# Transformer block: gated recurrence, softmax attention and routed experts with accumulated output

A Trainium2 kernel in Tile, and a series of changes to it. Each change is traced through the code, then its result is given.

The kernel runs a gated recurrence, attention, an output projection with a router, and a mixture of 32 experts, and it splits float32 operands into a high and a low part so that several matmuls form one accurate product. In `moe` the list `seq` holds the blocks of all experts: a full block has 128 rows, and the last block of an expert with an odd `CAPS` has 64. For each block `gather` fetches token rows, `rows` transposes and splits them, `gate_up` and `down` run the matmuls in PSUM, and an accumulating indirect DMA adds the result to `a["out"]`. A 64-row block keeps its high part in columns 0 to 63 of a tile and its low part in columns 64 to 127, so that one stationary operand carries both. Weight pieces are staged by `pump`, split by `split_next` and paced by `ahead`; semaphores are generated from the recorded accesses to tiles and tensors.

## The inputs

The reference program's inputs, by name, type and shape:

~~~text
x: float32 [1, 2048, 1024]
c: float32 [1, 1024]
ctx: float32 [1, 256, 1024]
c_ctx: float32 [1024]
w_mod: float32 [1, 1024, 6144]
b_mod: float32 [1, 6144]
norm1_w: float32 [1, 1024]
w_in: float32 [1, 1024, 2560]
w_s: float32 [1, 4, 128, 128]
b_s: float32 [1, 4, 128]
q_norm_w: float32 [1, 64]
k_norm_w: float32 [1, 64]
hgrn_lb_logits: float32 [1, 2, 256]
hgrn_norm_w: float32 [1, 64]
w_out: float32 [1, 1024, 1024]
norm2_w: float32 [1, 1024]
w_grp: float32 [1, 1024, 4]
b_grp: float32 [1, 4]
w_exp: float32 [1, 1024, 32]
b_exp: float32 [1, 32]
w1: float32 [1, 32, 1024, 512]
w3: float32 [1, 32, 1024, 512]
w2: float32 [1, 32, 512, 1024]
~~~

## The kernel

This version passes the check below. Parts that the changes do not touch are left out, as marked.

~~~python
import math
from contextlib import ExitStack
import numpy as np
import concourse.bass as bass
import concourse.tile as tile
from concourse import mybir
from concourse._compat import with_exitstack
F32 = mybir.dt.float32
F32R = mybir.dt.float32r
F16 = mybir.dt.float16
I32 = mybir.dt.int32
U8 = mybir.dt.uint8
AF = mybir.ActivationFunctionType
OP = mybir.AluOpType
AX = mybir.AxisListType
PSUM = bass.MemoryType.PSUM
DRAM = bass.MemoryType.DRAM
P = 128
D = 1024
KT = D // P
CTX = 256
SEQ = 2048
NT = (CTX + SEQ) // P
NC = CTX // P
EPS = 1e-6
ENGINES = {getattr(mybir.EngineType, e) for e in ("PE", "Activation", "DVE", "Pool")}
LV = 7
E_ = 32
UP = 4096.0
CAP = 2560
CAPS = [6] + [5] * 3 + [4] * 3 + [3] * 4 + [2] * 10 + [1] * 11
# ... lines 32 to 42 left out
    def __init__(self):
        self.q = []
    def add(self, n, fn):
        self.q.append([n, fn])
    def tick(self, n=1):
        for e in self.q:
            e[0] -= n
        due = [e for e in self.q if e[0] <= 0]
        self.q = [e for e in self.q if e[0] > 0]
        for _, fn in due:
            fn()
    def flush(self):
        while self.q:
            self.tick()
class Kern:
    def __init__(self, tc, a, scr):
        self.tc, self.nc, self.a, self.scr = tc, tc.nc, a, scr
    def split(self, hi, lo, src, hi_eng=None):
        nc = self.nc
        if hi_eng is None:
            nc.scalar.activation(hi, src, AF.Copy)
        else:
            hi_eng.tensor_copy(hi, src)
        nc.vector.tensor_tensor(lo, src, hi, op=OP.subtract)
    def mm3(self, out, l, r, start, stop):
        mm = self.nc.tensor.matmul
        mm(out, l[0], r[0], start=start, stop=False)
        mm(out, l[0], r[1], start=False, stop=False)
        mm(out, l[1], r[0], start=False, stop=stop)
    def mod(self):
        nc, tc, a, per = self.nc, self.tc, self.a, self.per
        self.mod_d = self.scr("mod_d", [2, 6 * D])
        self.A = per.tile([P, 2, KT], F32, name="A")
        self.B = per.tile([P, 2, KT], F32, name="B")
        n1 = per.tile([P, KT], F32, name="n1")
        with tc.tile_pool(name="modp", bufs=1, side="right", reuse_waits="tile") as wp:
# ... lines 79 to 81 left out
            ps = self.ps.tile([P, 4, P], F32, name="mod_t", tag=self.mod_tag[0], bufs=self.mod_tag[1])
# ... lines 83 to 89 left out
    def mod_gen(self, wp, tag, bufs, r):
        nc, a = self.nc, self.a
        ms = self.ms = wp.tile([P, 512], F32, name="ms", bufs=1)
# ... lines 93 to 95 left out
        def gemv(hf, w):
            sc = self.sc[:, 2 * k:2 * k + 32]
            for j in range(2):
                q = 2 * hf + j
                nc.tensor.matmul(ps[32 * q:32 * q + 32, :], sc, w[:, j * 512:(j + 1) * 512],
                                 start=(k == 0 or r > 0), stop=(k == KT - 1 or r > 0), tile_position=(0, 32 * q))
        def add(ps):
            nc.vector.tensor_tensor(ms, ps, ms, op=OP.add)
        for k in range(KT):
            if k == 0 and not r:
                ps = self.ps.tile([P, 512], F32, name="mod_ps", tag=self.mod_tag[0], bufs=self.mod_tag[1])
            for hf in range(2):
                w = wp.tile([P, 1024], F32, name="wm", tag=tag, bufs=bufs)
# ... lines 109 to 114 left out
            if r:
                yield
                ps = self.ps.tile([P, 512], F32, name="mod_ps", tag=self.mod_tag[0], bufs=self.mod_tag[1])
# ... lines 118 to 128 left out
    def rms_tok(self, i, pool, tag="xtok"):
        nc = self.nc
        xt = pool.tile([P, D], F32, name="xtok", tag=tag, bufs=self.XB if tag == "xtok" else 2)
        nc.sync.dma_start(xt, self.a["x_tok"][i * P:(i + 1) * P, :])
        return lambda: nc.scalar.activation(xt, xt, AF.Square, accum_out=self.ss[:, i:i + 1])
    def powm(self, out, ssum, n):
        nc = self.nc
        nc.gpsimd.tensor_scalar(out, ssum, 1.0 / n, EPS, op0=OP.mult, op1=OP.add)
        nc.gpsimd.tensor_tensor(out, out, self.mhalf.to_broadcast(list(out.shape)), op=OP.pow)
    def rbc(self, t0, n, pool):
        nc = self.nc
        R = pool.tile([P, n], F32, name="R", bufs=2)
        ps = self.ps.tile([P, 512], F32, name="ps_r", tag="pt", bufs=2)
# ... lines 142 to 146 left out
    XB, LP, UL = 3, 21, 7
    def h_gen(self, c, pool, hp, first):
        nc = self.nc
        m = 1 if c == 0 else 0
        hi = hp.tile([P, 2, KT, P], F32R, name="h_hi", bufs=2)
        lo = hp.tile([P, 2, KT, P], F32R, name="h_lo", bufs=2)
        yield hi, lo
        xs = []
        for s in range(2):
            xt = hp.tile([P, KT, P], F32, name="xT", tag="xtok", bufs=self.XB)
            nc.sync.dma_start(xt, self.a["xT"][2 * c + s])
            xs.append(xt)
        R = self.rbc(c * 256, 256, pool)
# ... lines 160 to 166 left out
        for s, xt in enumerate(xs):
            for k in range(KT):
                A, B = self.A[:, m, k:k + 1], self.B[:, m, k:k + 1]
# ... lines 170 to 181 left out
    def load_w(self, c0, cols, k0, ks, hi, lo, st, tag, bufs):
        nc = self.nc
        src = self.a["w_in"].rearrange("(k p) c -> p k c", p=P)
        w = st.tile([P, ks, cols], F32, name="wst", tag=tag, bufs=bufs)
        nc.sync.dma_start(w, src[:, k0:k0 + ks, c0:c0 + cols])
        def split(n=2 if ks * cols > 1024 else 1):
            for i in range(n):
                s, d = (slice(o + i * ks // n, o + (i + 1) * ks // n) for o in (0, k0))
                self.split(hi[:, d], lo[:, d], w[:, s])
                yield
        return split()
    def hgrn1(self):
# ... lines 194 to 199 left out
        with ExitStack() as es:
            cst = es.enter_context(tc.tile_pool(name="s1ac", bufs=1, reuse_waits="tile"))
            pool = es.enter_context(tc.tile_pool(name="s1a", bufs=2, reuse_waits="tile"))
            hp = es.enter_context(tc.tile_pool(name="s1ah", bufs=2, reuse_waits="tile"))
            self.mod_tag = "pj", 4
            cc = cst.tile([P, KT, 2], F32, name="cc")
# ... lines 206 to 210 left out
            lb = cst.tile([P, 4], F32, name="lb")
            olb = cst.tile([P, 4], F32, name="olb")
            lt = cst.tile([P, 4], F32, name="lt")
# ... lines 214 to 220 left out
            msk = cst.tile([P, LV, P], U8, name="msk")
            self.kz = [cst.tile([P, 4, 256], F32, name=f"kz{l}") for l in range(LV)]
            n = NT // 2
            H, X = {}, {}
            seq = list(range(1, n)) + [0]
            def hs(c, first=False):
                if first:
                    sq = [self.rms_tok(2 * c + i, pool, t) for i, t in enumerate(("F", "Ku"))]
# ... lines 229 to 244 left out
            wc = wcs.enter_context(tc.tile_pool(name="wC", bufs=1, side="right", reuse_waits="tile"))
            wv = [wc.tile([P, KT, 512], F32R, name="wv" + x) for x in "hl"]
            wq = [wc.tile([P, KT, 256], F32R, name="wq" + x) for x in "hl"]
            wz = [wc.tile([P, KT, 512], F32R, name="wz" + x) for x in "hl"]
# ... lines 249 to 253 left out
            mf = pool.tile([P, LV, P], F32, name="mf", tag="Ku")
# ... lines 255 to 261 left out
            def rest():
                for g in sp[2:]:
                    yield from g
                nc.vector.tensor_copy(msk, mf)
                yield
                for i in range(0, KT, 2):
                    yield from self.load_w(768, 512, i, 2, *wv, hp, "xtok", self.XB)
            def levels(*cs):
                for c in cs:
                    yield from self.hgrn_levels(c, pool, X.pop(c))
            def hs_last():
                yield from hs(seq[-1])
                self.hlast = H[seq[-1]]
# ... lines 275 to 286 left out
            def second_first():
                self.open_w()
                self.first = []
                for i in range(2):
                    p = self.ps.tile([P, self.W2["k"][1]], F32, name="p2k", tag="pj", bufs=4)
# ... lines 292 to 299 left out
    def stage_w(self, pool, hp):
# ... lines 301 to 303 left out
        def load(nm, k0, ks, pool, tag, bufs):
            c0, cols = self.W2[nm]
            w = pool.tile([P, ks, cols], F32, name="wst", tag=tag, bufs=bufs)
            self.nc.sync.dma_start(w, src[:, k0:k0 + ks, c0:c0 + cols])
            n = 1024 // cols
            for k in range(0, ks, n):
                self.wst.append((nm, k0 + k, n, w[:, k:k + n]))
# ... lines 311 to 317 left out
    def open_w(self):
        self.was = ExitStack()
        wp = self.was.enter_context(self.tc.tile_pool(name="wA", bufs=1, side="right", reuse_waits="tile"))
        for m, (c0, cols) in self.W2.items():
            self.wA[m] = [wp.tile([P, KT, cols], F32R, name="w" + m + x) for x in "hl"]
# ... lines 323 to 332 left out
    def proj2(self, p, h, nm):
        for k in range(KT):
            self.mm3(p, [x[:, k] for x in h], [x[:, k] for x in self.wA[nm]], k == 0, k == KT - 1)
            if k % 2:
                yield
    def hgrn_proj(self, c, pool, H, X):
# ... lines 339 to 342 left out
        def proj_cm(out, w, m):
            out = out.rearrange("p (s t) -> p s t", s=2)
            for k in range(KT):
                self.mm3(out, [x[:, k, m * P:(m + 1) * P] for x in w], [x[:, :, k] for x in h],
                         k == 0, k == KT - 1)
                if k % 2:
                    yield
        F = pool.tile([P, 4, 256], F32, name="F")
        Ku = pool.tile([P, 4, 256], F32, name="Ku")
        V = pool.tile([P, 2, 256], F32, name="V")
        X[c] = x = dict(F=F, K=Ku, V=V)
        L = Later()
        def step(g):
            for _ in g:
                L.tick()
                yield
        def gates(g, pz):
            gs = slice(2 * g, 2 * g + 2)
            def act():
                nc.scalar.activation(F[:, gs], pz, AF.Sigmoid)
                nc.scalar.activation(Ku[:, gs], pz, AF.Sigmoid, scale=-1.0)
            def scale():
                for i in (2 * g, 2 * g + 1):
                    nc.gpsimd.tensor_scalar(F[:, i], F[:, i], olb[:, i:i + 1], lb[:, i:i + 1],
                                            op0=OP.mult, op1=OP.add)
                    nc.gpsimd.tensor_scalar(Ku[:, i], Ku[:, i], olb[:, i:i + 1], None, op0=OP.mult)
            L.add(1, act)
            L.add(4, scale)
        for g in range(2):
            pz = ps.tile([P, 2, 256], F32, name="pz", tag="pj", bufs=4)
# ... lines 373 to 375 left out
        if not ctx:
            pq = ps.tile([P, 2, 256], F32, name="pq", tag="pj", bufs=4)
            for m in range(2):
                yield from step(proj_cm(pq[:, m], wq, m))
            sq = pool.tile([P, 2, 256], F32, name="sq", tag="t2k")
            Qu = pool.tile([P, 4, 256], F32, name="Qu", bufs=1)
            Q = x["Q"] = pool.tile([P, 4, 256], F32, name="Q")
            def silu():
                for y in range(2):
                    for z in range(2):
                        nc.vector.tensor_tensor(Qu[64 * z:64 * z + 64, y::2], pq[64 * y:64 * y + 64],
                                                sq[64 * y:64 * y + 64], op=OP.mult)
# ... lines 388 to 390 left out
            x["A"] = [pool.tile([P, 4, P], F32, name="Asc", bufs=4) for _ in range(2)]
        def diag(i):
            s = slice(i * P, (i + 1) * P)
            pa = ps.tile([P, 4, P], F32, name="pa", bufs=2)
            for hd in range(4):
                nc.tensor.matmul(pa[:, hd], Ku[:, hd, s], Qu[:, hd, s], start=True, stop=True)
            L.add(2, lambda: nc.vector.tensor_tensor(x["A"][i], pa, self.ident[:, None, :].to_broadcast([P, 4, P]),
                                                     op=OP.mult))
        def values(i, pv):
            def act():
                nc.scalar.activation(V[:, i], pv[:, :256], AF.Copy)
                if not ctx:
                    sg = pool.tile([P, 256], F32, name="sgg", tag="t1k")
                    nc.scalar.activation(sg, pv[:, 256:], AF.Sigmoid)
                    def gate():
                        nc.vector.tensor_tensor(sg, sg, pv[:, 256:], op=OP.mult)
                        nc.sync.dma_start(self.g_d[(2 * c - 2 + i) * P:(2 * c - 1 + i) * P], sg)
                    L.add(2, gate)
            L.add(1, act)
        for i in range(2):
            n = 256 if ctx else 512
            pv = ps.tile([P, 512], F32, name="pv", tag="pj", bufs=4)
# ... lines 413 to 421 left out
    def hgrn_levels(self, c, pool, X):
# ... lines 423 to 425 left out
        F, K, V = X["F"], X["K"], X["V"]
        Q, As = X.get("Q"), X.get("A")
        lo, up = slice(0, 64), slice(64, 128)
        T = [F.rearrange("p h t -> p (h t)")]
        pair = lambda y, b: y.rearrange("p h (n s b) -> p (h n) s b", s=2, b=b)
        def keys(l):
# ... lines 432 to 441 left out
            T2 = pool.tile([P, nb], F32, name=f"T{l}", bufs=1)
            nc.vector.tensor_tensor(T2, t[:, :, 0], t[:, :, 1], op=OP.mult)
            T.append(T2)
        def scores(l):
            pas = []
            for i in range(2):
                s = slice(i * P, (i + 1) * P)
                pa = ps.tile([P, 4, P], F32, name="pa", bufs=2)
# ... lines 450 to 453 left out
        def queries(l):
            b = 1 << l
            q, t = pair(Q, b), T[l].rearrange("p (n s) -> p n s", s=2)
            nb = t.shape[1]
            nc.gpsimd.tensor_tensor(q[lo, :, 1], q[lo, :, 1], t[lo, :, 0, None].to_broadcast([64, nb, b]), op=OP.mult)
            nc.vector.tensor_tensor(q[up, :, 0], q[up, :, 0], t[up, :, 1, None].to_broadcast([64, nb, b]), op=OP.mult)
# ... lines 460 to 478 left out
        for i in range(2):
            nc.vector.tensor_copy(self.Ta[:, 2 * c + i], T[LV].rearrange("p (h i) -> p i h", i=2)[:, i])
            pk = ps.tile([P, 4, P], F32, name="pk", tag="pt", bufs=2)
# ... lines 482 to 485 left out
        for pk in pks:
            Kt = pool.tile([P, 4, P], F32, name="Kt", tag="t2k")
# ... lines 488 to 490 left out
        for i in range(2):
            pu = ps.tile([P, 2, 4, 64], F32, name="pu", tag="pt", bufs=2)
# ... lines 493 to 499 left out
        for i, pu in enumerate(pus):
            j = 2 * c + i
            u = pool.tile([P, 256], F32, name="u", tag="t1k")
# ... lines 503 to 505 left out
            if not ctx:
                oi = pool.tile([P, 256], F32, name="oi", tag="t1k")
# ... lines 508 to 510 left out
    def hgrn2(self, pool):
        nc, ps, a = self.nc, self.ps, self.a
        U = pool.tile([P, NT + 1, 4, 64], F32, name="U", bufs=1)
        tmp = pool.tile([P, 4, 64], F32, name="stmp", bufs=1)
# ... lines 515 to 518 left out
        hn = pool.tile([P, 64], F32, name="hn", bufs=1)
# ... lines 520 to 522 left out
        def step(s, dst, src, j):
            t = self.Ta[s, j, :, None].to_broadcast([64, 4, 64])
            nc.vector.tensor_tensor(tmp[s], U[s, src], t, op=OP.mult)
            nc.vector.tensor_tensor(U[s, dst], tmp[s], U[s, dst], op=OP.add)
# ... lines 527 to 535 left out
        O = {}
        def front(n):
            rows = slice(n * P, (n + 1) * P)
            q = pool.tile([P, 4, P], F32, name="qcl")
            nc.sync.dma_start(q, self.QC_d[:, :, rows])
            o = pool.tile([P, 4, 64], F32, name="ol")
            nc.sync.dma_start(o, self.oi_d[rows].rearrange("p (h d) -> p h d", h=4))
            g = pool.tile([P, 4, 64], F32, name="gl2")
# ... lines 544 to 548 left out
            po = ps.tile([P, 4, 64], F32, name="po", tag="pa", bufs=2)
# ... lines 550 to 552 left out
            sq = pool.tile([P, 4, 64], F32, name="osq", bufs=1)
# ... lines 554 to 556 left out
            r = pool.tile([P, 4], F32, name="orr")
# ... lines 558 to 564 left out
        def gate(n):
            o, g, r = O[n]
            nc.vector.tensor_tensor(o, g, r[:, :, None].to_broadcast([P, 4, 64]), op=OP.mult)
        def put(n):
            self.put_yT(O.pop(n)[0].rearrange("p h d -> p (h d)"), 6, n, pool)
# ... lines 570 to 575 left out
    def second(self):
# ... lines 577 to 579 left out
        self.k2 = kp.tile([P, 2, NT, P], F32R, name="k2")
        self.VV = kp.tile([P, NT, 4, 64], F32R, name="VV")
        self.V16 = kp.tile([P, NT, 2, 64], F16, name="V16")
        with ExitStack() as es:
            cst = es.enter_context(tc.tile_pool(name="s1bc", bufs=1, reuse_waits="tile"))
            mk = lambda n: es.enter_context(tc.tile_pool(name=n, bufs=2, reuse_waits="tile"))
            pool, hp, midp, fp, endp = (mk("s1b" + x) for x in "thmfe")
            pool.tile([P, 90], F32, name="pad", bufs=1)
# ... lines 588 to 591 left out
            F, H, S, Q, KX, M = {}, {}, {}, {}, {}, {}
            def load(i):
                hf = fp.tile([P, KT, P], F32, name="hf", bufs=2)
                nc.sync.dma_start(hf, self.h_d[i])
                cs = endp.tile([P, 2, 64], F32, name="csn", bufs=2)
                for m, v in enumerate((a["cos"], a["sin"])):
                    nc.sync.dma_start(cs[:, m], v[(i - NC) * P:(i - NC + 1) * P])
                F[i] = hf, cs
            for i in order[NC:NC + 2]:
                load(i)
            ws = cst.tile([P, 4, P], F32, name="ws")
            nc.sync.dma_start(ws, a["w_sT"])
            bs = cst.tile([P, 4], F32, name="bs")
            nc.sync.dma_start(bs, a["b_sT"])
            wn = cst.tile([P, 2, 2, 2, 16], F32, name="wn")
            wx = cst.tile([P, 2, 2, 2, 16], F32, name="wx")
# ... lines 608 to 614 left out
            def parts(i):
                hf, cs = F.pop(i)
                h = [hp.tile([P, KT, P], F32R, name="h" + x, bufs=2) for x in "lh"][::-1]
                self.split(*h, hf)
                tb = pool.tile([P, 2, 2, 64], F32, name="tb", bufs=3)
                for m, v in enumerate((wn, wx)):
                    nc.gpsimd.tensor_tensor(tb[:, m], v, cs[:, m, None].to_broadcast([P, 2, 64]), op=OP.mult)
                H[i] = h, tb
            def stage_a(i, p, tb):
                r = pool.tile([P, 14], F32, name="r14", bufs=3)
                st = S[i] = dict(r=r, tb=tb)
                if "q" in p:
                    sq = st["sq"] = pool.tile([P, 8, 64], F32, name="sq", bufs=2)
# ... lines 628 to 630 left out
                if "a" in p:
                    gl = st["gl"] = endp.tile([P, 8, 64], F32, name="gl", bufs=2)
                    nc.scalar.activation(gl, p["a"].rearrange("p (h d) -> p h d", d=64), AF.Gelu_apprx_tanh)
                if "k" in p:
                    sk = st["sk"] = pool.tile([P, 2, 64], F32, name="sk", bufs=2)
# ... lines 636 to 639 left out
                if "a" in p:
                    sv = endp.tile([P, 4, 64], F32, name="sv", bufs=1)
# ... lines 642 to 659 left out
            def stage_b(i):
# ... lines 661 to 663 left out
                if "k" in st:
                    k = KX[i] = pool.tile([P, 2, 64], F32, name="kt", bufs=2)
# ... lines 666 to 668 left out
                if "q" in st:
                    q = Q[i] = midp.tile([P, 8, 64], F32, name="qtm", bufs=2)
# ... lines 671 to 677 left out
            def put_q(i):
                q, n = Q.pop(i), i - NC
                pt = ps.tile([P, 4, P], F32, name="pqt", tag="pt", bufs=2)
                for k in range(4):
                    nc.tensor.transpose(pt[:, k], q[:, 2 * k:2 * k + 2].rearrange("p h d -> p (h d)"), self.ident)
                qt = midp.tile([P, 4, P], F32, name="qt", bufs=1)
                nc.scalar.activation(qt, pt, AF.Copy)
                nc.sync.dma_start(self.qT_d[:, :, n * P:(n + 1) * P].rearrange("k p t -> p k t"), qt)
            def put_k(i):
                kx = KX.pop(i)
                pt = ps.tile([64, 2, P], F32, name="pkt", tag="pt", bufs=2)
                for g in range(2):
                    nc.tensor.transpose(pt[:, g], kx[:, g], self.ident)
                nc.scalar.activation(self.k2[0:64, :, i], pt, AF.Copy)
                nc.vector.tensor_tensor(self.k2[64:128, :, i], pt, self.k2[0:64, :, i], op=OP.subtract)
            def mix(i):
                gl = M.pop(i)
                pm = ps.tile([P, 4, 64], F32, name="pm", tag="pt", bufs=2)
# ... lines 696 to 711 left out
            def tiles(todo, prev):
                L = Later()
# ... lines 714 to 716 left out
                for n, (i, w) in enumerate(todo):
# ... lines 718 to 723 left out
                    for m in w:
                        p[m] = ps.tile([P, self.W2[m][1]], F32, name="p2" + m, tag="pj", bufs=4)
# ... lines 726 to 737 left out
            for i in late[:2]:
                load(i)
            def first():
                qf = self.load_q(0, 0, midp, "qt", 1)
                yield
                pre = self.prep(0, qf, pool, kp, 1, ("pt", 2))
                self.Q0 = next(pre)
                yield
                yield from pre
            weave((tiles([(i, "a") for i in late], []), 3 * 6), (first(), 24))
    QB = 512
    SHIFT = 8.0 * math.log(16.0)
    def load_q(self, b, h, pool, tag, bufs):
        qf = pool.tile([P, self.QB], F32, name="qf", tag=tag, bufs=bufs)
        src = self.qT_d[h // 2, (h % 2) * 64:(h % 2) * 64 + 64, b * self.QB:(b + 1) * self.QB]
        self.nc.sync.dma_start(qf[0:64], src)
        self.nc.sync.dma_start(qf[64:128], src)
        return qf
    def prep(self, h, qf, pool, qp, n, pt):
        nc, QB = self.nc, self.QB
        g = h // 4
        q2 = qp.tile([P, QB], F32R, name="q2", bufs=n)
        nc.scalar.activation(q2, qf, AF.Copy)
        qB = qp.tile([65, QB], F32R, name="qB", bufs=n)
        nc.vector.tensor_tensor(qB[0:64], qf[0:64], q2[0:64], op=OP.subtract)
        yield q2, qB
        mx = pool.tile([P, 4, 5], F32, name="mx")
        kk = self.k2[:, g].rearrange("p n t -> p (n t)")
        for t in range(4):
            for j in range(5):
                m = 512 if j < 4 else 256
                pm = self.ps.tile([P, 512], F32, name="pmx", tag=pt[0], bufs=pt[1])
# ... lines 770 to 773 left out
        nm = pool.tile([P, 4], F32, name="nm")
        nc.vector.tensor_reduce(nm, mx, axis=AX.X, op=OP.max, negate=True)
        yield
        pm = self.ps.tile([P, 512], F32, name="pmx", tag=pt[0], bufs=pt[1])
# ... lines 778 to 781 left out
    def recip(self, b, pool):
        nc = self.nc
        d = pool.tile([32, P], F32, name="dn", bufs=1)
# ... lines 785 to 790 left out
    LA, NB, NF, PL, SL = 5, 8, 6, 8, 2
    def attention(self):
# ... lines 793 to 795 left out
        with ExitStack() as es:
            pool = es.enter_context(tc.tile_pool(name="att", bufs=2, reuse_waits="tile"))
            ps = es.enter_context(tc.tile_pool(name="attps", bufs=2, space=PSUM, reuse_waits="tile"))
            cst = es.enter_context(tc.tile_pool(name="attc", bufs=1, reuse_waits="tile"))
            self.ps = ps
            one = cst.tile([P, 2, 64], F32R, name="one")
# ... lines 802 to 804 left out
            V1 = cst.tile([P, 2, NT, 2, 64], F16, name="V1")
# ... lines 806 to 808 left out
            kB = cst.tile([65, 2, NT, P], F32R, name="kB")
# ... lines 810 to 814 left out
            def scores(b, h, j, q, p):
                g = h // 4
                q2, qB = q
                s = ps.tile([P, QB], F32, name="s", bufs=3)
                nc.tensor.matmul(s, self.k2[:, g, j], q2, start=True, stop=False)
                nc.tensor.matmul(s, kB[:, g, j], qB, start=False, stop=True)
                pf = pool.tile([P, QB], F32, name="pf", bufs=self.NF)
                ph = pool.tile([P, QB], F32R, name="ph", bufs=self.NB)
                nc.scalar.activation(pf, s, AF.Exp, scale=0.125)
                nc.scalar.activation(ph, s, AF.Exp, scale=0.125)
                pl = pool.tile([P, QB], F16, name="pl", bufs=self.NB)
# ... lines 826 to 828 left out
            def pv():
                b, h, j, ph, pl, p = live.pop(0)
                g = h // 4
                if j == 0:
                    p += [ps.tile([P, QB], F32, name="p" + x, tag="pp", bufs=3) for x in "12"]
# ... lines 834 to 840 left out
            def fin(b, h, p1, p2):
                z = slice((h % 2) * 64, (h % 2) * 64 + 64)
                c = pool.tile([P, QB], F32, name="ec", bufs=1)
                t = pool.tile([P, QB], F32, name="ep", bufs=1)
# ... lines 845 to 867 left out
            def start(n, qf):
                pre = self.prep(todo[n][1], qf, pool, pool, 3, ("pmx", 2))
                return pre, next(pre)
            pre, nq = start(1, qf)
            qf = self.load_q(*todo[2], pool, "qf", 1)
            for n, (b, h) in enumerate(todo):
                p, more = [], n + 2 < len(todo)
                for j in range(NT):
# ... lines 876 to 884 left out
                    if (n * NT + j) % 8 == 5 and next(wo, 0) == 0 and not self.Y0:
                        w = self.wst_pool
                        self.Y0 = self.out_load(0, w.tile([P, 4, P], F32, name="rd0", tag="ms", bufs=1),
                                                *[w.tile([P, KT, P], t, name="y0" + x, tag=y, bufs=z) for x, t, y, z in
# ... lines 889 to 896 left out
    def put_yT(self, y, k0, n, pool):
        nc = self.nc
        pt = self.ps.tile([P, 2, P], F32, name="pyt", tag="pa", bufs=2)
        for i in range(2):
            nc.tensor.transpose(pt[:, i], y[:, i * P:(i + 1) * P], self.ident)
        yt = pool.tile([P, 2, P], F32, name="yt")
        nc.scalar.activation(yt, pt, AF.Copy)
        nc.sync.dma_start(self.yT_d[n, :, k0:k0 + 2], yt)
    def vec_bc(self, pool, name, off):
        t = pool.tile([P, D], F32, name=name)
        self.nc.sync.dma_start(t, self.mod_d[0:1, off * D:(off + 1) * D].to_broadcast([P, D]))
        return t
    def side_work(self):
# ... lines 910 to 914 left out
        for k in range(KT):
            w = self.wst_pool.tile([P, D], F32, name="wst", bufs=2)
# ... lines 917 to 922 left out
    def out_router(self):
# ... lines 924 to 926 left out
        with ExitStack() as es:
            cst = es.enter_context(tc.tile_pool(name="s3c", bufs=1, reuse_waits="tile"))
            pool = es.enter_context(tc.tile_pool(name="s3", bufs=2, reuse_waits="tile"))
            ps = es.enter_context(tc.tile_pool(name="s3p", bufs=2, space=PSUM, reuse_waits="tile"))
# ... lines 931 to 933 left out
            N = SEQ // P
            Y, X, L, R = {}, {}, {}, {}
            Y[0] = self.Y0
            for n in range(N + 2):
                if n + 1 < N:
                    Y[n + 1] = self.out_load(n + 1, pool.tile([P, 4, P], F32, name="rdl"),
                                             *[pool.tile([P, KT, P], t, name="y" + x) for x, t in zip("thl", (F32, F32R, F32R))])
                if n < N:
                    po = ps.tile([P, 2, 512], F32, name="pout")
# ... lines 943 to 959 left out
    def out_consts(self, cst, pool, cs):
# ... lines 961 to 964 left out
        n2 = cst.tile([P, D], F32, name="n2")
        nc.sync.dma_start(n2, a["n2"].to_broadcast([P, D]))
        nc.vector.scalar_tensor_tensor(A2, A2, 1.0, n2, op0=OP.add, op1=OP.mult)
        wr = cst.tile([P, KT, 36], F32, name="wr")
        nc.sync.dma_start(wr, a["w_r"].rearrange("(k p) e -> p k e", p=P))
        br = cst.tile([P, 36], F32, name="br")
        nc.sync.dma_start(br, a["b_r"].to_broadcast([P, 36]))
        tri = cst.tile([P, P], F32, name="tri")
        nc.sync.dma_start(tri, a["tri"])
        ones = cst.tile([P, P], F32, name="ones")
        nc.gpsimd.memset(ones, 1.0)
        im = cst.tile([P, 8], F32, name="im")
        nc.vector.tensor_scalar(im, self.iota[:, :8], -8.0, None, op0=OP.add)
        eoff = cst.tile([P, E_], F32, name="eoff")
        nc.vector.tensor_scalar(eoff, self.iota, float(CAP), None, op0=OP.mult)
        Mc = cst.tile([P, E_], F32, name="Mc")
        nc.gpsimd.memset(Mc, 0.0)
        dat = cst.tile([P, SEQ // P, 2, 2], I32, name="dat")
        for k in range(2):
            nc.gpsimd.iota(dat[:, :, k, 0], pattern=[[P, SEQ // P]], base=0, channel_multiplier=1)
        z = pool.tile([P, D], F32, name="xtok", tag="xtok")
# ... lines 986 to 999 left out
    def out_post(self, n, pool, po, cs):
        nc, a = self.nc, self.a
        rows = slice(n * P, (n + 1) * P)
        x = pool.tile([P, D], F32, name="xtok", tag="xtok")
        nc.sync.dma_start(x, a["x_tok"][CTX + n * P:CTX + (n + 1) * P, :])
        xn = pool.tile([P, D], F32, name="xn")
# ... lines 1006 to 1008 left out
        r = pool.tile([P, 1], F32, name="r2")
        nc.scalar.activation(x, xn, AF.Square, accum_out=r)
        self.powm(r, r, D)
        h2 = pool.tile([P, D], F32, name="h2")
# ... lines 1013 to 1016 left out
    def logits(self, n, pool, ps, h2, cs):
        nc = self.nc
        ht = pool.tile([P, KT, P], F32, name="h2T", bufs=1)
        for hf in range(2):
            pt = ps.tile([P, 4, P], F32, name="pht")
# ... lines 1022 to 1025 left out
        pl = ps.tile([P, 128], F32, name="plg")
# ... lines 1027 to 1030 left out
    def first_max(self, pool, v, m, n, im, name):
        nc = self.nc
        e = pool.tile([P, n], F32, name=name)
        nc.vector.scalar_tensor_tensor(e, v, m, im[:, :n], op0=OP.is_equal, op1=OP.mult)
        i = pool.tile([P, 1], F32, name=name + "i")
        nc.vector.tensor_reduce(i, e, axis=AX.X, op=OP.min)
        nc.vector.tensor_scalar(e, im[:, :n], i, None, op0=OP.is_equal)
        return e
    def route(self, n, pool, lgp, cs):
        nc = self.nc
        V = nc.vector
        T = lambda s, nm: pool.tile([P] + s, F32, name=nm)
# ... lines 1043 to 1072 left out
        M = T([2, 4, 8], "M")
# ... lines 1074 to 1080 left out
    def route_slots(self, n, pool, ps, cs, Mv, Ms, pl):
        nc = self.nc
        V = nc.vector
        T = lambda s, nm: pool.tile([P] + s, F32, name=nm)
# ... lines 1085 to 1089 left out
        S = T([E_], "S")
# ... lines 1091 to 1095 left out
        si = pool.tile([P, 2], I32, name="si")
# ... lines 1097 to 1101 left out
    def table_init(self, pool):
        nc = self.nc
        self.tab_d = self.scr("tab_d", [E_ * CAP, 2], I32)
        t = pool.tile([P, P, 2], I32, name="tinit", tag="t1k")
# ... lines 1106 to 1111 left out
    def ranks(self, pool, ps, ones, Mc):
        nc = self.nc
        V = nc.vector
        c = ps.tile([P, 128], F32, name="pcnt", tag="plg")
        nc.tensor.matmul(c[:, :E_], ones, Mc, start=True, stop=True)
        nc.tensor.matmul(c[:E_, 64:65], Mc, ones[:, 0:1], start=True, stop=True)
        T = lambda s, nm: pool.tile([E_] + s, F32, name=nm, bufs=1)
# ... lines 1119 to 1131 left out
        pp = ps.tile([P, 128], F32, name="pperm", tag="plg")
# ... lines 1133 to 1135 left out
        bi = pool.tile([E_, 1], I32, name="bi", bufs=1)
# ... lines 1137 to 1150 left out
        inc = ps.tile([P, 128], F32, name="pinc", tag="plg")
# ... lines 1152 to 1165 left out
        fb = ps.tile([P, 2, 64], F32, name="pfb", tag="plg")
# ... lines 1167 to 1170 left out
        tt = ps.tile([P, 128], F32, name="ptt", tag="plg")
# ... lines 1172 to 1174 left out
    PACE = 7.5
    def moe(self):
        nc, tc, a = self.nc, self.tc, self.a
        big = [r for r in range(E_) if CAPS[r] > 2]
        few = [r for r in range(E_) if CAPS[r] == 1]
        order = [r for p in zip(big, few) for r in p] + [r for r in range(E_) if CAPS[r] == 2]
        tabv = self.tab_d.rearrange("(e r) c -> e r c", e=E_)
        nb = lambda r: (CAPS[r] + 1) // 2
        seq = [(r, j) for r in order for j in range(nb(r))]
        half = lambda r, j: 2 * j + 1 == CAPS[r]
        with ExitStack() as es:
            pool = es.enter_context(tc.tile_pool(name="moe", bufs=2, reuse_waits="tile"))
            ps = es.enter_context(tc.tile_pool(name="moep", bufs=1, space=PSUM, reuse_waits="tile"))
            g2 = pool.tile([P, D], F32, name="g2", bufs=1)
            nc.sync.dma_start(g2, self.mod_d[0:1, 5 * D:6 * D].to_broadcast([P, D]))
            nc.vector.tensor_scalar(g2, g2, 1.0 / UP, None, op0=OP.mult)
            idx, XG, XT, AC, AT, W = {}, {}, {}, {}, {}, {}
            def fetch_idx(r):
                e = nc.gpsimd.value_load(self.perm[0:1, r:r + 1], min_val=0, max_val=E_ - 1)
                n = CAPS[r] // 2
                t = pool.tile([P, 4, 2], I32, name="idx", bufs=7)
                if n:
                    nc.gpsimd.dma_start(t[:, :n],
                                        tabv[bass.ds(e, 1), :n * P].rearrange("o (j p) c -> p (o j) c", p=P))
                idx[r] = t
                if CAPS[r] % 2:
                    nc.gpsimd.dma_start(t[:64, n:n + 1], tabv[bass.ds(e, 1), n * P:n * P + 64]
                                        .rearrange("o (j p) c -> p (o j) c", p=64))
            def pieces():
                use = []
                for i, (r, j) in enumerate(seq + [(None, 0)]):
                    if j == 0 and r is not None:
                        use += [(r, w, kk) for kk in range(4) for w in ("w1", "w3")]
                    if i and seq[i - 1][1] == 0:
                        use += [(seq[i - 1][0], "w2", k) for k in range(4)]
                ev = {}
                for r, w, k in use:
                    if r not in ev:
                        ev[r] = nc.sync.value_load(self.perm[0:1, r:r + 1], min_val=0, max_val=E_ - 1)
                    src = a[w][bass.ds(ev[r], 1)]
                    if w == "w2":
                        yield (r, w, k), src[:, k * P:(k + 1) * P, :].rearrange("o p f -> p (o f)")
# ... lines 1217 to 1222 left out
            def pump():
                p = next(gen, None)
                if p is None:
                    return
                st = pool.tile([P, 1024], F32, name="wstage", bufs=self.STG)
                nc.sync.dma_start(st if p[0][1] == "w2" else st.rearrange("p (k f) -> p k f", k=2), p[1])
                dq.append((p[0], st))
            def split_next():
# ... lines 1231 to 1234 left out
                h = pool.tile([P, 1024], F32R, name=tag + "h", bufs=n)
                l = pool.tile([P, 1024], F16, name=tag + "l", bufs=n)
# ... lines 1237 to 1240 left out
            def need(r, w, k):
                while (r, w, k) not in W:
                    split_next()
                    clock[0] = max(clock[0] - self.PACE, -self.PACE)
                return W[r, w, k]
            clock = [0.0]
            def ahead(t):
                clock[0] = min(clock[0] + t, 3 * self.PACE)
                while clock[0] >= self.PACE and dq and free[kind(dq[0][0][1])] > 0:
                    split_next()
                    clock[0] -= self.PACE
            def half16(o, x):
                nc.gpsimd.tensor_scalar(o, x, -65504.0, 65504.0, op0=OP.max, op1=OP.min)
            def gather(i):
                r, j = seq[i]
                n = 64 if half(r, j) else P
                xg = XG[i] = pool.tile([P, D], F32, name="xg", bufs=2)
                nc.gpsimd.indirect_dma_start(
                    out=xg[:n], out_offset=None, in_=self.h2_d,
                    in_offset=bass.IndirectOffsetOnAxis(ap=idx[r][:n, j, 0:1], axis=0))
            def rows(i):
                n = 64 if half(*seq[i]) else P
                xg = XG.pop(i)
                pt = ps.tile([P, KT, n], F32, name="pxt")
                for k in range(KT):
                    nc.tensor.transpose(pt[:, k], xg[:n, k * P:(k + 1) * P], self.ident[:n, :n])
                h = pool.tile([P, KT, P], F32R, name="xh", bufs=2)
                l = h[:, :, 64:] if n == 64 else pool.tile([P, KT, P], F32R, name="xl", bufs=2)
                b = pool.tile([P, KT, P], F16, name="xb", bufs=2)
                for s in range(2):
                    ss = slice(4 * s, 4 * s + 4)
                    self.split(h[:, ss, :n], l[:, ss], pt[:, ss])
                    half16(b[:, ss, :n], h[:, ss, :n])
                XT[i] = h, l, b
            def hidden(i):
                n = 64 if half(*seq[i]) else P
                ac = AC.pop(i)
                pt = ps.tile([P, 4, n], F32, name="pat")
                for k in range(4):
                    nc.tensor.transpose(pt[:, k], ac[:n, k * P:(k + 1) * P], self.ident[:n, :n])
                h = pool.tile([P, 4, P], F32R, name="ah", bufs=1)
                l = h[:, :, 64:] if n == 64 else pool.tile([P, 4, P], F32R, name="al", bufs=1)
                b = pool.tile([P, 4, P], F16, name="ab", bufs=1)
                self.split(h[:, :, :n], l, pt)
                half16(b[:, :, :n], h[:, :, :n])
                AT[i] = h, l, b
            def mm(i, out, x, ws, cs, last):
                small = half(*seq[i])
                h, l, b = x
                first = small and (cs[0] // 2) % 2 == 1
                for low in ((True, False) if first else (False, True)):
                    for m, c in enumerate(cs):
                        for s in range(2):
                            w = ws[s][m][low]
                            if not low:
                                nc.tensor.matmul(out[s], h[:, c], w, start=(c == 0), stop=(first and c == last))
                                if not small:
                                    nc.tensor.matmul(out[s], l[:, c], w, start=False, stop=False)
                            elif small:
                                z = slice(64 * s, 64 * s + 64)
                                nc.tensor.matmul(out[s][z], b[:, c, :64], w, start=False, stop=False,
                                                 tile_position=(0, 64 * s))
                            else:
                                nc.tensor.matmul(out[s], b[:, c], w, start=False, stop=(c == last))
            def gate_up(i):
                r, j = seq[i]
                x = XT.pop(i)
                p1 = ps.tile([P, 512], F32, name="ph1")
                p3 = ps.tile([P, 512], F32, name="ph3")
                for kk in range(4):
                    pcs = [need(r, w, kk) for w in ("w1", "w3")]
                    ws = [[[v[:, k * 512:(k + 1) * 512] for v in pc] for k in range(2)] for pc in pcs]
                    mm(i, (p1, p3), x, ws, (2 * kk, 2 * kk + 1), KT - 1)
                    if j == nb(r) - 1:
                        free["w13"] += 2
                    ahead(6.5 if half(r, j) else 12)
                    yield
                sg = pool.tile([P, 512], F32, name="sg", bufs=1)
                ac = AC[i] = pool.tile([P, 512], F32, name="ac", bufs=1)
                if half(r, j):
                    z = slice(0, 64)
                    nc.scalar.activation(sg[z], p1[64:], AF.Copy)
                    nc.scalar.activation(ac[z], p3[64:], AF.Copy)
                    nc.vector.tensor_tensor(sg[z], p1[z], sg[z], op=OP.add)
                    nc.vector.tensor_tensor(ac[z], p3[z], ac[z], op=OP.add)
                    nc.scalar.activation(sg[z], sg[z], AF.Silu, scale=1.0 / UP)
                    nc.vector.scalar_tensor_tensor(ac[z], ac[z], 1.0 / UP, sg[z], op0=OP.mult, op1=OP.mult)
                else:
                    nc.scalar.activation(sg, p1, AF.Silu, scale=1.0 / UP)
                    nc.vector.scalar_tensor_tensor(ac, p3, 1.0 / UP, sg, op0=OP.mult, op1=OP.mult)
                yield
            def down(i):
                r, j = seq[i]
                x = AT.pop(i)
                py = ps.tile([P, 2, 512], F32, name="py")
                out = py[:, 0], py[:, 1]
# ... lines 1337 to 1343 left out
                y = pool.tile([P, D], F32, name="ysb", bufs=1)
                src = pf = py.rearrange("p a b -> p (a b)")
                n = P
                if half(r, j):
# ... lines 1348 to 1350 left out
                    src = y
                nc.vector.scalar_tensor_tensor(y[:n], src[:n], idx[r][:n, j, 1:2].bitcast(F32), g2[:n],
                                               op0=OP.mult, op1=OP.mult)
                nc.gpsimd.indirect_dma_start(
                    out=a["out"], out_offset=bass.IndirectOffsetOnAxis(ap=idx[r][:n, j, 0:1], axis=0),
                    in_=y[:n], in_offset=None, compute_op=OP.add)
            def fetch(i):
                if i < len(seq) and seq[i][1] == 0:
                    fetch_idx(seq[i][0])
            N = len(seq)
            with tc.manual_schedule(engines=ENGINES):
# ... lines 1362 to 1368 left out
                for i in range(N):
# ... lines 1370 to 1376 left out
                    next(g)
# ... lines 1378 to 1384 left out
                down(N - 1)
        self.overflow()
    def overflow(self):
        nc, tc, a = self.nc, self.tc, self.a
        n = nc.values_load(self.fbn[0:1, 0:1], min_val=0, max_val=64)
        with tc.For_i(0, n, 1) as i:
            with tc.tile_pool(name="ov", bufs=1) as pool, tc.tile_pool(name="ovp", bufs=1, space=PSUM) as ps:
                g2 = pool.tile([P, D], F32, name="g2o")
                nc.sync.dma_start(g2, self.mod_d[0:1, 5 * D:6 * D].to_broadcast([P, D]))
                e = nc.sync.value_load(self.fbl[0:1, 0, bass.ds(i, 1)], min_val=0, max_val=E_ - 1)
                row = nc.sync.value_load(self.fbl[0:1, 1, bass.ds(i, 1)], min_val=0, max_val=E_ * CAP - P)
                t = pool.tile([P, 2], I32, name="idxo")
                nc.sync.dma_start(t, self.tab_d[bass.ds(row, P)])
                xg = pool.tile([P, D], F32, name="xgo")
                nc.gpsimd.indirect_dma_start(out=xg, out_offset=None, in_=self.h2_d,
                                             in_offset=bass.IndirectOffsetOnAxis(ap=t[:, 0:1], axis=0))
                xt = pool.tile([P, KT, P], F32, name="xto")
                pt = ps.tile([P, KT, P], F32, name="pto")
                for k in range(KT):
                    nc.tensor.transpose(pt[:, k], xg[:, k * P:(k + 1) * P], self.ident)
                for s in range(2):
                    nc.vector.tensor_copy(xt[:, 4 * s:4 * s + 4], pt[:, 4 * s:4 * s + 4])
                hs = []
                for nm in ("w1", "w3"):
                    p = ps.tile([P, 512], F32, name="po" + nm)
                    for k in range(KT):
                        w = pool.tile([P, 512], F32, name="wo", bufs=3)
# ... lines 1412 to 1414 left out
                sg = pool.tile([P, 512], F32, name="sgo")
                nc.scalar.activation(sg, hs[0], AF.Silu)
                nc.vector.tensor_tensor(sg, hs[1], sg, op=OP.mult)
                pa = ps.tile([P, 4, P], F32, name="pao")
                for k in range(4):
                    nc.tensor.transpose(pa[:, k], sg[:, k * P:(k + 1) * P], self.ident)
                at = pool.tile([P, 4, P], F32, name="ato")
                nc.vector.tensor_copy(at, pa)
                py = ps.tile([P, 2, 512], F32, name="pyo")
                for k in range(4):
                    w = pool.tile([P, D], F32, name="w2o", bufs=2)
# ... lines 1426 to 1429 left out
                y = pool.tile([P, D], F32, name="yo")
# ... lines 1431 to 1434 left out
    def run(self):
        nc, tc, a = self.nc, self.tc, self.a
        with ExitStack() as es:
            self.per = es.enter_context(tc.tile_pool(name="per", bufs=1))
            per = self.per
            self.ident = per.tile([P, P], F32, name="ident")
            nc.sync.dma_start(self.ident, a["ident"])
            self.mhalf = per.tile([P, 1], F32, name="mhalf")
            nc.gpsimd.memset(self.mhalf, -0.5)
            self.ss = per.tile([P, NT], F32, name="ss")
            self.rs = per.tile([P, NT], F32, name="rs")
            self.sc = per.tile([P, 2 * KT + 30], F32, name="sc")
            self.perm = per.tile([1, E_], I32, name="perm")
            self.fbl = per.tile([1, 2, 64], I32, name="fbl")
            self.fbn = per.tile([1, 1], I32, name="fbn")
            self.yT_d = self.scr("yT_d", [SEQ // P, P, KT, P])
            self.Ta = per.tile([P, NT, 4], F32, name="Ta")
            self.iota = per.tile([P, E_], F32, name="iota")
            nc.gpsimd.iota(self.iota, pattern=[[1, E_]], base=0, channel_multiplier=0,
                           allow_small_or_imprecise_dtypes=True)
            with tc.manual_schedule(engines=ENGINES):
                psx = ExitStack()
                self.ps = psx.enter_context(tc.tile_pool(name="s1p", bufs=2, space=PSUM, reuse_waits="tile"))
                self.hgrn1()
                kps = es.enter_context(ExitStack())
                self.kp = kps.enter_context(tc.tile_pool(name="kp", bufs=1, reuse_waits="tile"))
# ... lines 1461 to 1463 left out
            with kps:
                wos = ExitStack()
                wp = wos.enter_context(tc.tile_pool(name="wO", bufs=1, side="right", reuse_waits="tile"))
                self.wO = [wp.tile([P, KT, D], F32R, name="wO" + x) for x in "hl"]
                self.wst_pool = wos.enter_context(tc.tile_pool(name="attw", bufs=1, side="right", reuse_waits="tile"))
# ... lines 1469 to 1473 left out
def host(inputs):
# ... lines 1475 to 1493 left out
    C = np.ascontiguousarray
# ... lines 1495 to 1508 left out
def hybrid_block(tc, args, names):
    a = dict(zip(names, args))
    with tc.tile_pool(name="scratch", bufs=1, space=DRAM) as dp:
        Kern(tc, a, lambda n, s, d=F32: dp.tile(s, d, name=n)).run()
def kernel(**inputs):
# ... lines 1514 to 1517 left out
    for name, arr in host(inputs).items():
# ... lines 1519 to 1521 left out
        args.append(nc.dram_tensor(f"in_{name}_dram", arr.shape, mybir.dt.from_np(arr.dtype),
                                   kind="ExternalInput").ap())
    names.append("out")
    args.append(nc.dram_tensor("out_0_dram", (SEQ + P, D), F32, kind="ExternalOutput").ap())
# ... lines 1526 to 1530 left out
~~~

## The check

Each version is built for the chip and then run in the instruction-level simulator with its race detector on. The run must end, and the outputs must be finite and agree with the reference within bounds. A version can fail by a data race (a PSUM bank conflict among them), a semaphore race, a deadlock, NaN or inf, wrong values, a read of memory that it has not written, or a refusal by the build. The simulator fills memory that was never written with NaN and refuses most reads of bytes that still belong to an earlier tile. Tile gives a tile its slot at its first write; tiles of one tag take their slots in the order in which the code first writes them, while other ready work may be reordered; a deadlock over slots is found when the kernel is built.

## Change 1, to the kernel above

~~~diff
--- before.py
+++ after.py
@@ -1264,12 +1264,11 @@
                 pt = ps.tile([P, KT, n], F32, name="pxt")
                 for k in range(KT):
                     nc.tensor.transpose(pt[:, k], xg[:n, k * P:(k + 1) * P], self.ident[:n, :n])
-                h = pool.tile([P, KT, P], F32R, name="xh", bufs=2)
-                l = h[:, :, 64:] if n == 64 else pool.tile([P, KT, P], F32R, name="xl", bufs=2)
+                h, l = (pool.tile([P, KT, P], F32R, name="x" + x, bufs=2) for x in "hl")
                 b = pool.tile([P, KT, P], F16, name="xb", bufs=2)
                 for s in range(2):
                     ss = slice(4 * s, 4 * s + 4)
-                    self.split(h[:, ss, :n], l[:, ss], pt[:, ss])
+                    self.split(h[:, ss, :n], l[:, ss, :n], pt[:, ss])
                     half16(b[:, ss, :n], h[:, ss, :n])
                 XT[i] = h, l, b
             def hidden(i):
~~~

The change has `rows` allocate an `xl` tile for every block, and writes the low part of a 64-row block there instead of into columns 64 to 127 of `xh`. Two things are to be checked: whether every column of `xh` that `mm` reads through `h[:, c]` is written for the current block, and whether the product with the low part still reaches `p1[64:]` and `p3[64:]` in `gate_up`.

`order` begins 0, 21, 1, 22, so `seq` begins (0, 0), (0, 1), (0, 2), (21, 0). Expert 0 has `CAPS` 6, and its three blocks are full: `split` fills all 128 columns of their `xh`, in both slots of the tag. Expert 21 has `CAPS` 1, so block 3 has n = 64. For it `rows` writes `h[:, ss, :n]`, columns 0 to 63, and no other line writes this `xh`. In `gate_up(3)` with kk = 0, `first` is False, and the first matmul of `mm` takes `h[:, c]`, 128 columns wide. Columns 64 to 127 still hold bytes of an earlier full block's `xh`, and the simulator refuses that read.

A stationary column becomes an output partition, so what `h[:, c]` adds to `p1[64:]` and `p3[64:]` comes from columns 64 to 127 of `xh`. The only matmul on `l` stands under `if not small:`, so nothing reads a half block's `xl`, and the low product is lost. `gate_up` adds `p1[64:]` to `p1[z]`, so a chip would compute wrong rows too. That sum follows the matmuls, so the refused read is met first.

Verdict: it reads memory that it has not written, or goes out of bounds.

Result: the version read memory that it had not written, or went out of bounds.

~~~text
RuntimeError: Attempt to read data for sbuf tensor xh_20421 (id: 3336) accessed memory that's potentially conflicting with
  - xh_20097 (line 1267, 
~~~

## Change 2, to the kernel above

~~~diff
--- before.py
+++ after.py
@@ -1172,12 +1172,13 @@
         nc.tensor.matmul(tt[0:1, 0:1], ov, ones[:E_, 0:1], start=True, stop=True)
         V.tensor_copy(self.fbn, tt[0:1, 0:1])
     W13, W2R, STG = 15, 7, 5
-    PACE = 7.5
+    PACE = 5.0
     def moe(self):
         nc, tc, a = self.nc, self.tc, self.a
         big = [r for r in range(E_) if CAPS[r] > 2]
+        two = [r for r in range(E_) if CAPS[r] == 2]
         few = [r for r in range(E_) if CAPS[r] == 1]
-        order = [r for p in zip(big, few) for r in p] + [r for r in range(E_) if CAPS[r] == 2]
+        order = [t[i] for i in range(max(map(len, (big, two, few)))) for t in (big, two, few) if i < len(t)]
         tabv = self.tab_d.rearrange("(e r) c -> e r c", e=E_)
         nb = lambda r: (CAPS[r] + 1) // 2
         seq = [(r, j) for r in order for j in range(nb(r))]
~~~

The change interleaves the experts whose `CAPS` is 2 with the larger and smaller ones in `order`, and lowers `PACE` to 5.0. Two things are to be checked: whether the seven `idx` slots cover every expert between its `fetch_idx` and its last read in `down`, and whether the pieces from `pieces` reach `need` in `seq` order with weight slots free when `split_next` takes them.

The lists hold 11, 10 and 11 experts, so `order` names each of the 32 once: 0, 11, 21, 1, 12, 22, and at the end 30, 10, 31. With `bufs=7` an expert takes over the slot of the expert seven places earlier. Six experts lie between the two, and any six in a row include two from `big`, each with at least two blocks. The reuse is therefore at least 2·2 + 4 + 1 = 9 blocks after the old expert's last block. The kernel above ends with 31 and ten one-block experts, where this distance is 7, and its unchanged fetch distance works there. Nine blocks leave more room.

`use` is built from `seq` itself: `w13` pieces of an expert at its first block, its `w2` pieces one block later. When `need` splits a `w13` piece, the previous expert's eight were released in its last `gate_up`, so at most 8 of 15 slots are held. For `w2` the last `down` has released its four, so at most 4 of 7 are. `ahead` splits only while `free[kind(dq[0][0][1])] > 0`. `PACE` shifts when a piece is split, never the order of pieces.

Verdict: it passes the check.

Result: the version passed the check.

## Change 3, to the kernel above

~~~diff
--- before.py
+++ after.py
@@ -1341,7 +1341,7 @@
                     if j == nb(r) - 1:
                         free["w2"] += 2
                     ahead(6.5 if half(r, j) else 12)
-                y = pool.tile([P, D], F32, name="ysb", bufs=1)
+                y = pool.tile([P, D], F32, name="ysb", bufs=2)
                 src = pf = py.rearrange("p a b -> p (a b)")
                 n = P
                 if half(r, j):
~~~

The change gives the `ysb` tile in `down` two slots instead of one. Two things are to be checked: whether the `moe` pool with one more 4 KiB slot per partition fits in SBUF beside the other open pools, and whether successive accumulating scatters into `a["out"]` stay ordered when the next block's `y` no longer waits for the same slot.

Per partition the `moe` pool holds 22 split weight pieces of 6,144 bytes (`W13` 15, `W2R` 7), five `wstage` of 4,096, `g2` 4,096, `xg` 8,192, `xh`, `xl` and `xb` 20,480, the `ah` group 5,120, `sg` and `ac` 4,096 and `idx` 224. With two `ysb` slots, 8,192 bytes, the sum is 206,048. The `per` tiles add 2,176, which makes 208,224. The SBUF page of the Trainium skill gives about 208 KiB usable. With one slot about 8,700 bytes remain, less than the 18,432 of `k2` alone, so `kp` and the larger `wO` are already closed. The pool fits.

With one slot, the next write of `y` also waited for the previous scatter to finish reading. With two, it waits for the scatter two blocks back. Both DMAs still write `a["out"]` at row offsets known only at run time. That is a write-after-write pair on one tensor, and the waits are generated from recorded accesses, so the later DMA waits for the earlier one's completion. This is the order that the skill's DMA page asks of accumulating DMAs, and it does not depend on the slot of `y`.

Verdict: it passes the check.

Result: the version passed the check.

## Change 4, to the kernel above

~~~diff
--- before.py
+++ after.py
@@ -1278,10 +1278,9 @@
                 pt = ps.tile([P, 4, n], F32, name="pat")
                 for k in range(4):
                     nc.tensor.transpose(pt[:, k], ac[:n, k * P:(k + 1) * P], self.ident[:n, :n])
-                h = pool.tile([P, 4, P], F32R, name="ah", bufs=1)
-                l = h[:, :, 64:] if n == 64 else pool.tile([P, 4, P], F32R, name="al", bufs=1)
+                h, l = (pool.tile([P, 4, P], F32R, name="a" + x, bufs=1) for x in "hl")
                 b = pool.tile([P, 4, P], F16, name="ab", bufs=1)
-                self.split(h[:, :, :n], l, pt)
+                self.split(h[:, :, :n], l[:, :, :n], pt)
                 half16(b[:, :, :n], h[:, :, :n])
                 AT[i] = h, l, b
             def mm(i, out, x, ws, cs, last):
~~~

The change has `hidden` allocate an `al` tile for every block, and writes a 64-row block's low part there instead of into the upper columns of `ah`. Two things are to be checked: whether the single `al` slot is released by its readers before the next block writes it, and whether all 128 columns of `ah` that `mm` reads through `h[:, c]` hold the values `down` needs.

`al` has one slot. For a full block its readers are the matmuls on `l[:, c]` in `mm`, and the next block's `split` waits for them before it writes. For a 64-row block that matmul is skipped by `if not small:`, so the tile is written and never read, and its slot is released after the write. The slot of `al` causes no fault, but the low part stored there reaches no product.

`order` begins 0, 21, so `seq` begins with three blocks of expert 0, whose `CAPS` is 6, and then (21, 0), a half block. `hidden(2)` fills all 128 columns of `ah`. `hidden(3)` takes the same single slot and writes only `h[:, :, :n]`, columns 0 to 63. The `down` of block 3 hands this tile to `mm`, where `h[:, c]` is a stationary operand of 128 columns. Columns 64 to 127 still belong to block 2's `ah`, and the simulator refuses the read. A chip would multiply block 2's values into output partitions 64 to 127 in place of the low part. That loss is a second fault, behind the refused read.

Verdict: it reads memory that it has not written, or goes out of bounds.

Result: the version read memory that it had not written, or went out of bounds.

~~~text
RuntimeError: Attempt to read data for sbuf tensor ah_20731 (id: 3396) accessed memory that's potentially conflicting with
  - ah_20559 (line 1281, 
~~~
